# A change to a kernel

A Trainium2 kernel in raw Bass. Each change is traced through the code before it is run; then its result is given, and at the end why.

## The inputs

From the reference program:

~~~python
D_MODEL = 1024
BATCH = 1
SEQ = 1024
DEPTH = 1
DEC_BATCH = 8
DEC_SEQ = 8
PAST_LEN = 4096
PAGE_SIZE = 128
HEAD_DIM = 64
W_A = D_MODEL // 2
W_B = D_MODEL // 4
W_C = D_MODEL // 4
W_MIX = W_A + W_B + W_C
H_A = W_A // HEAD_DIM
KV_A = 2
REP_A = H_A // KV_A
Q_COLS = H_A * HEAD_DIM
KV_COLS = KV_A * HEAD_DIM
L_CMP = 32
SEL_BLOCK = 64
TOP_K = 16
N_LOCAL_FORCED = 2
FORCE_SCORE = 1.0e4
WINDOW = 512
WIN_QBLK = 128
SEL_QBLK = 64
CONV_B = 31
GN_GROUPS = 4
CONV_C = 4
LRU_BLOCKS = 4
LRU_BW = W_C // LRU_BLOCKS
LRU_C = 8.0
NUM_BUCKETS = 32
MAX_DISTANCE = 128
SM_SCALE = HEAD_DIM ** -0.5
EPS = 1e-6
NEG = -1e30
_SIZES = (Q_COLS, KV_COLS, KV_COLS, KV_COLS, KV_COLS, KV_COLS, KV_COLS, 3 * H_A, W_A, 2 * W_B, W_B, W_C, W_C)
D_IN = Q_COLS + 6 * KV_COLS + 3 * H_A + W_A + 3 * W_B + 2 * W_C
kernel_name = 'hymba_nsa_conformer_rglru_step'
~~~

The reference program's inputs, by name, type and shape:

~~~text
x_prompt: float32 [1, 1024, 1024]
x_sample: float32 [8, 8, 1024]
cache_cmp_k: float32 [1, 320, 128, 2, 64]
cache_cmp_v: float32 [1, 320, 128, 2, 64]
cache_sel_k: float32 [1, 320, 128, 2, 64]
cache_sel_v: float32 [1, 320, 128, 2, 64]
cache_win_k: float32 [1, 8, 512, 2, 64]
cache_win_v: float32 [1, 8, 512, 2, 64]
state_conv_b: float32 [1, 8, 30, 256]
state_conv_c: float32 [1, 8, 3, 256]
state_rglru: float32 [1, 8, 256]
page_table: int32 [8, 32]
rel_bias: float32 [32, 8]
g_pre: float32 [1, 1024]
g_post: float32 [1, 1024]
w_in: float32 [1, 1024, 3096]
w_out: float32 [1, 1024, 1024]
w_cmp_k: float32 [1, 32, 64]
w_cmp_v: float32 [1, 32, 64]
conv_b_w: float32 [1, 31, 256]
conv_b_b: float32 [1, 256]
gn_gain: float32 [1, 256]
gn_bias: float32 [1, 256]
w_pw_b: float32 [1, 256, 256]
conv_c_w: float32 [1, 4, 256]
conv_c_b: float32 [1, 256]
w_lru_a: float32 [1, 4, 64, 64]
b_lru_a: float32 [1, 256]
w_lru_x: float32 [1, 4, 64, 64]
b_lru_x: float32 [1, 256]
lru_lambda: float32 [1, 256]
~~~

## The kernel

This version passes the check below. Parts that the changes do not touch are left out, as marked.

~~~python
from contextlib import ExitStack
import numpy as np
import concourse.bass as bass
from concourse import mybir
F32 = mybir.dt.float32
I32 = mybir.dt.int32
ALU = mybir.AluOpType
ACT = mybir.ActivationFunctionType
X = mybir.AxisListType.X
P = 128
D = 1024
T = 1024
NB = 8
DS = 8
S = NB * DS
TOK = T + S
NT = T // P
KD = D // P
HD = 64
G = 2
R = 4
# ... lines 22 to 29 left out
NCB = PAST // L_CMP
# ... lines 31 to 127 left out
def program(nc, dram, outs, scratch):
    with ExitStack() as ctx:
# ... lines 130 to 142 left out
        FREE = at["proj"] + 6 * TOK
# ... lines 144 to 161 left out
        ident = c_("ident")
# ... lines 163 to 179 left out
        late = sb("late", [P, 1536])
# ... lines 181 to 190 left out
        PS = ctx.enter_context(nc.psum_tensor("PS", [P, 8 * 512], F32))
        def bank(b, n=1):
            return PS[:, 512 * b:512 * (b + n)]
# ... lines 194 to 215 left out
        SEM = {}
# ... lines 217 to 241 left out
        def act_strip(act):
            act.wait_ge(startup_evac, 4)
            act.dma_start(scratch["strip"], strip[0:H, :].rearrange("h (o c) -> h o c", o=1).to_broadcast([H, P, SKEW])).then_inc(strip_out, 16)
# ... lines 245 to 271 left out
        def pool_compress(pool):
            pool.wait_ge(rows_ready, 1)
            pool.wait_ge(ld_x[8], 16)
            for n in range(2 * NB):
                src = dram["cmp_k"] if n < NB else dram["cmp_v"]
                if n == NB:
                    pool.wait_ge(k_compressed, 1)
                    pool.dma_start(wcmp, dram["w_cmp_v"].to_broadcast([P, L_CMP * HD])).then_inc(ld_wcmp_v, 16)
# ... lines 280 to 284 left out
        def act_startup(act):
            for u in range(4):
                act.dma_start(rel[u * BUCKETS:(u + 1) * BUCKETS, 0:H], dram["rel_bias"]).then_inc(ld_rel, 16)
            act.dma_start(rel[:, H:2 * H], dram["rel_bias"][BUCKETS - 1:BUCKETS, :].to_broadcast([P, H])).then_inc(ld_rel, 16)
            act.dma_start(pages[:, :], dram["pages"]).then_inc(ld_pg, 16)
            act.dma_start(par[:, :], dram["parameters"]).then_inc(ld_par, 16)
            def loads():
# ... lines 292 to 296 left out
                act.dma_start(wcmp, dram["w_cmp_k"].to_broadcast([P, L_CMP * HD])).then_inc(ld_wcmp, 16)
# ... lines 298 to 303 left out
            for n in range(9):
# ... lines 305 to 307 left out
                act.activation(late[0:rows, 0:D], xn[0:rows, n, :], ACT.Square, accum_out=ssq[0:rows, n:n + 1]).then_inc(sq_done, 1)
# ... lines 309 to 313 left out
        def act_tables(act):
# ... lines 315 to 320 left out
            act.activation(strip[0:H, :], b[0:H, 0:SKEW], ACT.Copy, scale=-1.0).then_inc(startup_evac, 1)
# ... lines 322 to 364 left out
        def act_softplus(act):
# ... lines 366 to 368 left out
            act.activation(spl[:, 2:4], spl[:, 0:2], ACT.Exp, scale=-1.0).then_inc(a_done, 1)
# ... lines 370 to 372 left out
        def act_gates(act, k0, k1):
            for k, (c, t0, n) in enumerate(CC + CC):
                if k0 <= k < k1:
# ... lines 376 to 378 left out
                    bias = p_("b_a" if k < 6 else "b_x", c)
                    act.activation(dst, mail_bank(m)[:, 0:n], ACT.Sigmoid, bias=bias).then_inc(taken[m % 2], 1)
# ... lines 381 to 383 left out
        def act_decay(act, step):
            for c in range(2):
                if step == 0:
                    act.wait_ge(scan_in, c + 1)
                    act.activation(i_gate[c], r_gate(c), ACT.Tanh, scale=spl[:, 10 + c:11 + c]).then_inc(a_done, 1)
                    act.drain()
                    act.activation(r_gate(c), r_gate(c), ACT.Exp, scale=spl[:, 12 + c:13 + c]).then_inc(a_done, 1)
# ... lines 391 to 401 left out
        def act_swish(act):
            for c in range(2):
                act.wait_ge(norm_done, 6 + 3 * (c + 1))
                act.activation(conv[c], conv[c], ACT.Silu, scale=p_("gn_gain", c), bias=p_("gn_bias", c)).then_inc(silu_n, 1)
# ... lines 406 to 449 left out
        def dve_startup(dve):
# ... lines 451 to 455 left out
            def scale(n):
# ... lines 457 to 508 left out
        def dve_xc(dve):
            for s in range(2):
                dve.wait_ge(proj_sb[s], PORDER.index(2) + 1)
# ... lines 512 to 588 left out
        def dve_mean(dve, k0, k1):
            for k, (c, t0, n) in list(enumerate(CC))[k0:k1]:
# ... lines 591 to 596 left out
        def dve_var(dve, k0, k1):
            for k, (c, t0, n) in list(enumerate(CC))[k0:k1]:
# ... lines 599 to 604 left out
        def dve_normalise(dve):
            for k, (c, t0, n) in enumerate(CC):
# ... lines 607 to 619 left out
        def pe_tables(pe):
# ... lines 621 to 629 left out
            for c in range(2):
                pe.transpose(b[:, 384 + 24 * c:408 + 24 * c], states[0:24, 512 + c * P:512 + (c + 1) * P], ident[0:24, 0:24])
                last = pe.transpose(b[:, 432 + NB * c:440 + NB * c], states[0:NB, 768 + c * P:768 + (c + 1) * P], ident[0:NB, 0:NB])
            post(pe, M_TB, last)
            b = mail_bank(M_TB + 1)
            for c in range(2):
                for a in range(2):
                    last = pe.transpose(b[:, 240 * c + 120 * a:240 * c + 120 * (a + 1)],
                                        states[0:120, 256 * a + c * P:256 * a + (c + 1) * P], ident[0:120, 0:120])
# ... lines 639 to 648 left out
        def pe_startup(pe):
            pe.wait_ge(ld_cst, 16)
            def turn(n):
                pe.wait_ge(x_scaled, n + 1)
                rows = P if n < NT else S
                for h in range(2):
# ... lines 655 to 657 left out
                    for k in range(4):
                        kk = 4 * h + k
                        last = pe.transpose(bank(6 + m % 2)[:, k * P:k * P + rows], xn[0:rows, n, kk * P:(kk + 1) * P], ident[0:rows, 0:rows])
                    last.then_inc(x_turned, 1)
            def chunk(s, j):
# ... lines 663 to 665 left out
                for k in range(KD):
                    last = pe.matmul(bank(3 * s + j)[:, 0:n], ring[:, s, k * P:(k + 1) * P], xT[:, k, t0:t0 + n], start=(k == 0), stop=(k == KD - 1))
# ... lines 668 to 683 left out
        def pe_project(pe, n, q0=0, q1=6):
            for q in range(q0, q1):
# ... lines 686 to 690 left out
                for k in range(KD):
                    last = pe.matmul(bank(3 * s + j)[:, 0:w], ring[:, s, k * P:(k + 1) * P],
# ... lines 693 to 695 left out
        def pe_states_c(pe):
            for s in range(2):
                pe.wait_ge(proj_sb[s], PORDER.index(2) + 1)
            b = mail_bank(M_STC)
            bank_free(pe, M_STC)
            for c in range(2):
                x = proj[:, XC + c, :]
                pe.transpose(b[0:3, c * P:(c + 1) * P], x[:, T - 3:T], ident)
                last = pe.transpose(b[0:S, 256 + c * P:256 + (c + 1) * P], x[:, T:], ident)
            post(pe, M_STC, last)
        def pe_states_b(pe):
# ... lines 707 to 709 left out
            for c in range(2):
                pe.transpose(b[0:CB_W - 1, c * P:(c + 1) * P], uu[c][:, T - CB_W + 1:T], ident)
                last = pe.transpose(b[0:S, 256 + c * P:256 + (c + 1) * P], uu[c][:, T:], ident)
            post(pe, M_STB, last)
        def pe_gates(pe, k0, k1):
            if k0 == 0:
                pe.wait_ge(ld_wbc, 16)
                pe.wait_ge(uc_done, 1)
            for k, (c, t0, n) in list(enumerate(CC + CC))[k0:k1]:
# ... lines 719 to 721 left out
        def pe_mean(pe, k0, k1):
            pe.wait_ge(conv_done, 2)
            for k, (c, t0, n) in list(enumerate(CC))[k0:k1]:
# ... lines 725 to 727 left out
        def pe_var(pe, k0, k1):
            for k, (c, t0, n) in list(enumerate(CC))[k0:k1]:
# ... lines 730 to 741 left out
        def pe_last_states(pe):
# ... lines 743 to 745 left out
            for c in range(2):
                last = pe.transpose(mail_bank(m)[0:1 + NB, c * P:(c + 1) * P], i_gate[c][:, T - 1::DS], ident)
            post(pe, m, last)
        def pe_branch_gates(pe):
            pe.wait_ge(ld_wc, 16)
            pe.wait_ge(pads_done, 2)
            for j, (t0, n) in enumerate(CHUNKS):
# ... lines 753 to 759 left out
        def pe_turn_gates(pe):
            bank_free(pe, M_GT)
            pe.wait_ge(gates_sb, 3)
            for n in range(NT + 1):
                w = P if n < NT else S
                last = pe.matmul(mail_bank(M_GT)[0:w, n * 3 * H:(n + 1) * 3 * H], gates_t[:, n * P:n * P + w], c_("fold"), start=True, stop=True)
            post(pe, M_GT, last)
        def carve(a, n):
            return MAIN[:, a:a + n]
        X0 = at["xT"]
        NAT = [VS, VW, KC, VC, KS, KW]
        nat = carve(X0, 6 * 9 * P).rearrange("p (s n c) -> p s n c", s=6, n=9)
        oraw = carve(X0 + 2 * 9 * P, 2 * 4 * 512).rearrange("p (b c n) -> p b c n", b=2, c=4)
        a1 = X0 + 6 * 9 * P
        ptc = carve(a1, NT * G * P).rearrange("p (i g q) -> p i g q", i=NT, g=G)
        prob = carve(a1 + 2048, 4 * 512).rearrange("p (b g n) -> p b g n", b=2, g=G)
        probt = carve(a1 + 4096, 4 * 512).rearrange("p (b g n) -> p b g n", b=2, g=G)
        vb = carve(a1 + 6144, R * P).rearrange("p (r c) -> p r c", r=R)
        oo = carve(a1 + 6656, 2 * R * P).rearrange("p (b n) -> p b n", b=2)
        peaks_p = carve(a1 + 7680, 64).rearrange("p (b u) -> p b u", b=2)
# ... lines 780 to 786 stand in the diff
        vd = carve(X0, 2 * PAST).rearrange("p (b n) -> p b n", b=2)
        selectors = carve(at["proj"] + 2 * TOK, 4 * 3 * P)
        NEW = PAST
        NEW_W = PAST + 3 * DS
        SN = PAST + 4 * DS + WIN
        sd = carve(X0 + 8192, SN)
        a2 = X0 + 8192 + SN
        ptd2 = carve(a2, 2 * 512).rearrange("p (b n) -> p b n", b=2)
        assert a2 + 1024 <= FREE
        ktc = proj_flat[:, QT * TOK:QT * TOK + 2 * 1024].rearrange("p (a b n) -> p a b n", a=2, b=2)
        kw_d = diag[:, 0:4, :].rearrange("p h c -> p (h c)").rearrange("p (b n) -> p b n", b=2)
        vw_d = diag[:, 4:8, :].rearrange("p h c -> p (h c)").rearrange("p (b n) -> p b n", b=2)
        kct = late[:, 0:NB * P]
        scd = late[:, NB * P:NB * P + 4 * P].rearrange("p (a n) -> p a n", a=4)
# ... lines 801 to 806 left out
        mc, lc, top8 = extc_flat[:, 0:64], extc_flat[:, 64:128], extc_flat[:, 128:144]
        vn = cwb
        halves = carve(a1 + 8016, 256)
        pair4 = halves.rearrange("p (a n) -> p a n", a=4)
        kcn_flat = kcn[:, :, :].rearrange("p b c -> p (b c)")
        qbd = kcn_flat[:, 0:NB * Q].rearrange("p (b q) -> p b q", b=NB)
        vnt = kcn_flat[:, NB * Q:NB * Q + NB * 2 * DS]
        mask2 = kcn_flat[:, 640:768]
        osb, osb1 = kcn_flat[:, 768:896], kcn_flat[:, 896:960]
        gd = sb("gd", [P, 4, 3])
        sm = sb("sm", [P, 48])
        sms = [sm[:, :], proj_flat[:, (QT + 3) * TOK:(QT + 3) * TOK + 48]]
# ... lines 819 to 825 stand in the diff
            assert n not in SEM
            SEM[n] = sem(n)
        kw_ld, vw_ld, dp_sb, dv = [[sem(f"{n}{b}") for b in range(2)] for n in "kw_ld vw_ld dp_sb dv".split()]
        kd_ld, vd_ld = [[sem(f"{n}{b}") for b in range(4)] for n in "kd_ld vd_ld".split()]
        ld_wo = [sem("ld_wo0"), sem("ld_wo1")]
        xo_ld, y_st = [sem(f"xo_ld{b}") for b in range(3)], [sem(f"y_st{b}") for b in range(3)]
        def wait_projections(eng, i=NPROJ // 2):
            for s in range(2):
                eng.wait_ge(proj_sb[s], i)
        def pe_natural(pe):
            wait_projections(pe)
            for n in range(9):
                w = P if n < NT else S
                if n >= 2:
                    pe.wait_ge(SEM["nat_sb"], n - 1)
                b = bank(2 * (n % 2), 2)
                for s, c in enumerate(NAT):
                    last = pe.transpose(b[0:w, s * P:(s + 1) * P], proj[:, c, n * P:n * P + w], ident)
                last.then_inc(SEM["nat_ps"], 1)
        def act_natural(act):
            for n in range(9):
                w = P if n < NT else S
                act.wait_ge(SEM["nat_ps"], n + 1)
                o, i = nat[0:w, :, n, :], bank(2 * (n % 2), 2)[0:w, 0:6 * P].rearrange("p (s c) -> p s c", s=6)
# ... lines 850 to 852 left out
        def sp_natural(sp):
            for k, key in enumerate(("win_k", "win_v")):
                sp.dma_start(outs[11 + 2 * k][0, :, 0:WIN - DS].rearrange("b w g d -> b w (g d)"), dram[key][:, DS:, :]).then_inc(out_done, 16)
            wait_natural(sp)
            for s, o in ((2, 2), (3, 4), (4, 6), (0, 8)):
                sp.dma_start(outs[o][0, 0].rearrange("(n p) g d -> p n (g d)", p=P), nat[:, s, 0:NT, :]).then_inc(SEM["nat_out"], 16)
                sp.dma_start(outs[o + 1][0].rearrange("b t g d -> (b t) (g d)"), nat[0:S, s, 8, :]).then_inc(SEM["nat_out"], 16)
            for s, o in ((5, 10), (1, 12)):
                sp.dma_start(outs[o][0, 0].rearrange("(n p) g d -> p n (g d)", p=P), nat[:, s, NT - WIN // P:NT, :]).then_inc(SEM["nat_out"], 16)
                sp.dma_start(outs[o + 1][0, :, WIN - DS:].rearrange("b t g d -> b t (g d)"), nat[0:S, s, 8, :]).then_inc(SEM["nat_out"], 16)
        def dve_prompt_blocks(dve):
            wait_projections(dve, 8)
            q = proj[:, QT:QT + R, :]
            dve.tensor_scalar(q[:, :, 0:T], q[:, :, 0:T], -HD ** -0.5, None, ALU.mult)
            dve.tensor_scalar(q[:, :, T:], q[:, :, T:], HD ** -0.5, None, ALU.mult)
            dve.memset(kcb, 0.0)
            for k, (c, w) in enumerate(((KC, "wk"), (VC, "wv"))):
                wb = p_(w, 0, L_CMP).rearrange("p (o j) -> p o j", o=1).to_broadcast([P, T // L_CMP, L_CMP])
# ... lines 871 to 874 left out
                dve.tensor_reduce(kcs[:, k, :], prod, X, ALU.add)
            dve.drain()
            for g in range(G):
                dve.tensor_scalar(kcb[g * HD:(g + 1) * HD, g * 32:(g + 1) * 32], kcs[g * HD:(g + 1) * HD, 0, :], -1.0, None, ALU.mult)
            dve.tensor_copy(vc4.rearrange("p (r n) -> p r n", r=R), kcs[:, 1:2, :].to_broadcast([P, R, 32]))
            dve.drain().then_inc(SEM["kc_ready"], 1)
        def pe_prompt_blocks(pe):
            pe.wait_ge(SEM["kc_ready"], 1)
            bank_free(pe, M_VC)
            post(pe, M_VC, pe.transpose(mail_bank(M_VC)[:, 0:P], vc4, ident))
        def pe_prompt_scores(pe, m):
            bank_free(pe, m)
            s = mail_bank(m).rearrange("p (i r n) -> p i r n", i=2, r=R)
            for j in range(2):
                i = 2 * (m - M_PC) + j
                for r in range(R):
# ... lines 891 to 895 left out
        def dve_prompt_scores(dve, m):
            o = sc.rearrange("p (i g r n) -> p i g r n", i=NT, r=R, g=G)
            posted(dve, m)
            for j in range(2):
                i = 2 * (m - M_PC) + j
                s = mail_bank(m)[:, j * 256:(j + 1) * 256].rearrange("p (r g n) -> p g r n", r=R, g=G)
                b = cbias[:, :, 28 - 4 * i:60 - 4 * i].rearrange("p (g r) n -> p g r n", g=G)
                last = dve.tensor_tensor(o[:, i], s, b, ALU.add)
            last.then_inc(taken[m % 2], 1)
        def dve_prompt_cmp(dve):
            dve.wait_ge(taken[(M_PC + 3) % 2], (M_PC + 3) // 2 + 1)
            rows = sc.rearrange("p (h n) -> p h n", n=32)
            spread = lambda x: x.rearrange("p (h o) -> p h o", o=1).to_broadcast([P, 64, 32])
            dve.drain()
            dve.tensor_reduce(mc, rows, X, ALU.max)
# ... lines 911 to 914 left out
        def dve_prompt_norm(dve):
            rows = sc.rearrange("p (h n) -> p h n", n=32)
            spread = lambda x: x.rearrange("p (h o) -> p h o", o=1).to_broadcast([P, 64, 32])
            dve.wait_ge(SEM["cmp_exp"], 1)
            dve.tensor_reduce(lc, rows, X, ALU.add)
# ... lines 920 to 928 left out
        def act_prompt_exp(act):
            act.wait_ge(SEM["cmp_max"], 1)
            act.activation(sc, sc, ACT.Exp).then_inc(SEM["cmp_exp"], 1)
        def pe_prompt_turn(pe):
            pe.wait_ge(SEM["cmp_p"], 1)
            wait_natural(pe)
            for k in range(2 * NT):
                last = pe.transpose(bank(0, 4)[:, k * P:(k + 1) * P], sc[:, k * P:(k + 1) * P], ident)
            last.then_inc(SEM["cmp_pt_ps"], 1)
        def act_prompt_turn(act):
            act.wait_ge(SEM["cmp_pt_ps"], 1)
            flat = ptc.rearrange("p i g q -> p (i g q)")
            for h in range(2):
                act.activation(flat[:, h * T:(h + 1) * T], bank(2 * h, 2), ACT.Copy)
# ... lines 943 to 948 left out
        def pe_decode_keys(pe):
            pe.wait_ge(k_compressed, 1)
            for m in range(M_KT, M_KT + 2):
                bank_free(pe, m)
                for b in range(4):
                    last = pe.transpose(mail_bank(m)[:, b * P:(b + 1) * P], kcn[:, 4 * (m - M_KT) + b, :], ident)
# ... lines 955 to 962 left out
        def dve_decode_queries(dve):
# ... lines 964 to 966 left out
            for g in range(G):
                rows = slice(g * HD, (g + 1) * HD)
                for r in range(R):
                    dve.tensor_copy(qbd[rows].rearrange("p b (g t r) -> p b g t r", g=G, r=R)[:, :, g, :, r],
                                    proj[rows, QT + r, T:].rearrange("p (b t) -> p b t", b=NB))
            dve.drain().then_inc(SEM["qbd_ready"], 1)
        def dve_new_values(dve):
            wait_projections(dve, 10)
            for k, c in enumerate((VS, VW)):
# ... lines 976 to 995 left out
        def dve_decode_scores(dve):
            posted(dve, M_TG)
            hm = c_("head").rearrange("p (o h) -> p o h", o=1).to_broadcast([P, 12, H])
            dve.tensor_tensor(gtmp[:, :, :], mail_bank(M_TG)[:, 0:96].rearrange("p (a h) -> p a h", h=H), hm, ALU.mult).then_inc(taken[M_TG % 2], 1)
            dve.wait_ge(taken[M_TG % 2], M_TG // 2 + 1)
            dve.tensor_reduce(gd[:, :, :].rearrange("p a b -> p (a b)"), gtmp[:, :, :], X, ALU.add)
            posted(dve, M_DC)
            spread = lambda x: x.rearrange("p (a o) -> p a o", o=1).to_broadcast([P, 4, P])
            bias = dec_bias[:, 0:NCB].rearrange("p (o n) -> p o n", o=1).to_broadcast([P, 4, P])
            dve.tensor_tensor(scd, mail_bank(M_DC).rearrange("p (a n) -> p a n", a=4), bias, ALU.add).then_inc(taken[M_DC % 2], 1)
            dve.wait_ge(taken[M_DC % 2], M_DC // 2 + 1)
            dve.tensor_reduce(sm[:, 0:4], scd, X, ALU.max)
            dve.drain()
            dve.tensor_tensor(scd, scd, spread(sm[:, 0:4]), ALU.subtract).then_inc(SEM["dc_sub"], 1)
        def dve_decode_norm(dve):
            spread = lambda x: x.rearrange("p (a o) -> p a o", o=1).to_broadcast([P, 4, P])
            dve.wait_ge(SEM["dc_exp"], 1)
            dve.tensor_reduce(sm[:, 4:8], scd, X, ALU.add)
# ... lines 1014 to 1022 left out
        def act_decode_exp(act):
            act.wait_ge(SEM["dc_sub"], 1)
            act.activation(scd, scd, ACT.Exp).then_inc(SEM["dc_exp"], 1)
        def pe_importance(pe):
# ... lines 1027 to 1033 left out
            for pr in range(4):
                last = pe.transpose(mail_bank(M_DPT)[:, pr * P:(pr + 1) * P], scd[:, pr, :], ident)
# ... lines 1036 to 1052 left out
        def pe_masks(pe):
# ... lines 1054 to 1058 left out
            pe.wait_ge(SEM["vnt_ready"], 1)
            for h in range(2):
                m = M_VN + h
                bank_free(pe, m)
                for b in range(4):
                    last = pe.transpose(mail_bank(m)[0:2 * DS, b * P:(b + 1) * P], vnt[:, (4 * h + b) * 2 * DS:(4 * h + b + 1) * 2 * DS], ident)
                post(pe, m, last)
        def act_masks(act):
            posted(act, M_MASK)
            act.activation(halves, mail_bank(M_MASK)[:, 0:4 * NBLK], ACT.Copy).then_inc(taken[M_MASK % 2], 1)
            for h in range(2):
                posted(act, M_VN + h)
# ... lines 1071 to 1084 stand in the diff
                heads = 1 if nk_ == 3 else 4 // nk_
                for r0 in range(0, R, heads):
                    STEPS.append((i, c, br, k0, nk_, kind, r0, heads))
                PARTS.append((i, c, first, len(STEPS)))
            TILE_STEPS[i] = (first_step, len(STEPS))
            TILE_PARTS[i] = len(parts)
# ... lines 1091 to 1096 stand in the diff
        SECOND = set()
        while n < len(PARTS):
            i, c, a, b = PARTS[n]
            if b - a == 1 and n + 1 < len(PARTS) and PARTS[n + 1][3] - PARTS[n + 1][2] == 1:
                BATCH.append([a, a + 1])
                SECOND.add(n + 1)
                n += 2
            else:
                BATCH += [list(range(k, min(k + 2, b))) for k in range(a, b, 2)]
                n += 1
        B_OF = {k: b for b, ks in enumerate(BATCH) for k in ks}
        PART_OF = {k: n for n, p in enumerate(PARTS) for k in range(p[2], p[3])}
        def batch(b):
            return BATCH[b] if 0 <= b < len(BATCH) else []
        ROUND = [("s", k) for k in BATCH[0]]
        for b in range(len(BATCH)):
            ROUND += [("t", k) for k in BATCH[b]] + [("s", k) for k in batch(b + 1)]
        PLACE = {x: n for n, x in enumerate(ROUND)}
        def score_set(k, g):
            return bank(2 * (PLACE["s", k] % 3) + g)
        def turn_set(k, g):
            return bank(2 * (PLACE["t", k] % 3) + g)
        def values_bank(n):
            return bank(7 if n in SECOND else 6)
        def done_batch(i):
            return B_OF[TILE_STEPS[i][1] - 1]
        SLOTS = [(b, j) for b in range(1, len(BATCH) + 1) for j in range(len(BATCH[b - 1]))
                 if not any(PART_OF[k] in SECOND for k in BATCH[b - 1])]
        TAIL = len(BATCH) + 1
        SLOTS += [(TAIL, j) for j in range(2 * R)]
        SIDE, at_slot = [], 0
        for i in ORDER:
            for c in [None] + [PARTS[n][1] for n in range(FIRST_PART[i], LAST_PART[i] + 1)]:
                while SLOTS[at_slot][0] < done_batch(i) + (c is not None):
                    at_slot += 1
                SIDE.append((SLOTS[at_slot], i, "cmp" if c is None else "weight", c))
                at_slot += 1
        LAST_SIDE = {i: max(m for m, x in enumerate(SIDE) if x[1] == i) for i in ORDER}
        def dve_pairs_prepare(dve):
# ... lines 1136 to 1138 left out
            dve.wait_ge(taken[M_VC % 2], M_VC // 2 + 1)
            dve.drain()
            for r in range(R):
                dve.tensor_copy(vb[32 * r:32 * r + 32, r, :], vct[32 * r:32 * r + 32, :])
            dve.drain().then_inc(SEM["vb_ready"], 1)
        def act_pairs(act):
            def evac(k):
                for g in range(G):
                    n = width(k)
                    act.wait_ge(SEM["t_ps"], 2 * k + g + 1)
                    if k >= 2:
                        act.wait_ge(SEM["pv_ps"], k - 1)
# ... lines 1151 to 1162 stand in the diff
                act.activation(gap, gap, ACT.Exp).then_inc(SEM["stat_exp"], 1)
            for b, ks in enumerate(BATCH):
                for k in ks:
                    exp(k)
                for i in range(NT - 1, 3, -1):
                    if done_batch(i) == b:
                        join(i)
                for k in ks:
                    evac(k)
        def dve_pairs(dve):
            def peak(k):
                i, c, br, k0, nk_, kind, r0, heads = STEPS[k]
                n = width(k)
                dve.wait_ge(SEM["s_ps"], k + 1)
# ... lines 1177 to 1183 stand in the diff
                            v = s.rearrange("p (a n) -> p a n", a=2)
                            dve.tensor_tensor_reduce(v, v, diag[:, 0:h + 1:h, :], 1.0, BIG, ALU.add, ALU.min, m).then_inc(SEM["s_max"], 1)
                        else:
                            dve.tensor_tensor(s[:, n - 2 * P:], s[:, n - 2 * P:], diag[:, h, :], ALU.add)
                            dve.drain()
                            dve.tensor_reduce(m, s, X, ALU.min).then_inc(SEM["s_max"], 1)
                    else:
                        v = s.rearrange("p (h n) -> p h n", h=heads)
                        if kind == "near":
                            dve.tensor_tensor(v, v, diag[:, h:h + heads, 2 * P - nk_ * P:], ALU.add)
                            dve.drain()
                        if kind == "edge":
# ... lines 1196 to 1211 stand in the diff
            def gaps(i):
                pk, gp, w, top = views(i)
                dve.tensor_tensor(top, pk[:, :, 0, :], pk[:, :, 1, :], ALU.min)
                dve.drain()
                for f in range(2):
# ... lines 1217 to 1228 stand in the diff
                    dve.tensor_tensor(top, w[:, :, 0, :], w[:, :, 1, :], ALU.add)
                    dve.drain()
                    dve.reciprocal(lsum, lsum)
                    dve.drain()
                    dve.tensor_tensor(by_head, by_head, gate, ALU.mult)
                    dve.drain()
                    for f in range(2):
                        last = dve.tensor_tensor(w[:, :, f, :], gp[:, :, f, :], top, ALU.mult)
# ... lines 1237 to 1278 stand in the diff
            for m, (at_, i, kind, c) in enumerate(SIDE):
                if kind == "weight":
# ... lines 1281 to 1292 stand in the diff
                pe.wait_ge(SEM["side_sb"], m)
            behind = [n for n in SECOND if B_OF[PARTS[n][2]] + 1 < at_[0]]
            if behind:
                pe.wait_ge(SEM["o_sb2"], max(behind) + 1)
            if kind == "cmp":
                for r in range(R):
                    for g in range(G):
                        last = pe.matmul(bank(7)[g * HD:(g + 1) * HD, r * P:(r + 1) * P], vb[:, r, g * HD:(g + 1) * HD], ptc[:, i, g, :], start=True, stop=True)
            else:
                pe.wait_ge(SEM["w_ready"], ORDER.index(i) + 1)
# ... lines 1303 to 1309 stand in the diff
            for h in range(2):
                pe.wait_ge(taken[(M_VN + h) % 2], (M_VN + h) // 2 + 1)
            pe.wait_ge(SEM["vb_ready"], 1)
            def place_free(kind, k):
                n = PLACE[kind, k] - 3
                if n >= 0:
                    before, m = ROUND[n]
                    pe.wait_ge(SEM["p_sb"] if before == "s" else SEM["t_sb"], 2 * m + 2)
            def scores(k):
                i, c, br, k0, nk_, kind, r0, heads = STEPS[k]
                place_free("s", k)
                for h in range(heads):
                    for g in range(G):
                        rows = slice(g * HD, (g + 1) * HD)
                        last = pe.matmul(score_set(k, g)[:, h * nk_ * P:(h + 1) * nk_ * P], proj[rows, QT + r0 + h, i * P:(i + 1) * P],
                                         proj[rows, (KS, KW)[br], k0 * P:(k0 + nk_) * P], start=True, stop=True)
                last.then_inc(SEM["s_ps"], 1)
            def turn(k):
                for g in range(G):
                    pe.wait_ge(SEM["p_sb"], 2 * k + g + 1)
                    if g == 0:
                        place_free("t", k)
                    for e in range(width(k) // P):
                        last = pe.transpose(turn_set(k, g)[:, e * P:(e + 1) * P], prob[:, k % 2, g, e * P:(e + 1) * P], ident)
                    last.then_inc(SEM["t_ps"], 1)
            def values(k):
                i, c, br, k0, nk_, kind, r0, heads = STEPS[k]
                n = PART_OF[k]
                if k == PARTS[n][2]:
                    if n in SECOND:
                        pe.wait_ge(SEM["side_sb"], sum(x[0][0] <= B_OF[k] for x in SIDE))
                    else:
                        free = max((m for m in range(n) if m not in SECOND), default=-1)
                        pe.wait_ge(SEM["o_sb2"], free + 1) if free >= 0 else None
                for g in range(G):
                    pe.wait_ge(SEM["t_sb"], 2 * k + g + 1)
                for e in range(nk_):
                    for g in range(G):
                        p = probt[:, k % 2, g, 0:width(k)].rearrange("p (h e q) -> p h e q", h=heads, e=nk_)[:, :, e, :]
                        o = values_bank(n)[g * HD:(g + 1) * HD, r0 * P:(r0 + heads) * P].rearrange("p (h q) -> p h q", h=heads)
                        last = pe.matmul(o, nat[:, br, k0 + e, g * HD:(g + 1) * HD], p, start=(e == 0), stop=(e == nk_ - 1))
                last.then_inc(SEM["pv_ps"], 1)
            for k in BATCH[0]:
                scores(k)
            for b in range(TAIL + 1):
                for j, k in enumerate(batch(b - 1)):
                    values(k)
                    for m, item in enumerate(SIDE):
                        if item[0] == (b, j):
                            pe_side(pe, m)
                for k in batch(b):
                    turn(k)
                if b == len(BATCH) - 1:
                    pe_decode_keys_turn(pe, 0, 0)
                for k in batch(b + 1):
                    scores(k)
        TAIL_SIDES = [m for m, item in enumerate(SIDE) if item[0][0] == TAIL]
        NC = PAST // 512
        ROUNDS = 5
        QUARTERS = [(b2, g, 32 * (2 * b2 + g)) for b2 in range(2) for g in range(G)]
# ... lines 1370 to 1378 left out
        def keys_bank(b2):
            return bank(KEYS + b2)
        def turned_bank(c):
            return bank(TURNED + c % 2)
        def scores_bank(r, c):
            return bank(SCORED + k_no(r, c) % 2)
        def gather(p):
            o = bank(6 + p % 2)
            return o[:, 0:HD], o[:, HD:2 * HD], o[:, 2 * HD:3 * HD], o[:, 3 * HD:3 * HD + P], o[:, 3 * HD + P:3 * HD + P + 2 * DS]
# ... lines 1388 to 1407 left out
        def pool_decode(pool):
            pool.wait_ge(SEM["oz"], NT)
# ... lines 1410 to 1418 left out
        def sp_decode(sp):
# ... lines 1420 to 1422 left out
            sp.wait_ge(SEM["s_max"], 2 * NS)
# ... lines 1424 to 1445 left out
        def act_decode(act):
            def keys(r, c):
# ... lines 1448 to 1450 left out
                act.activation(ktc[:, k_no(r, c) % 2].rearrange("p b n -> p (b n)"), bank(KEYS, 2), ACT.Copy).then_inc(SEM["kt_sb"], 1)
            def exp(p, n):
# ... lines 1453 to 1458 left out
                act.activation(sd[:, a:b], sd[:, a:b], ACT.Exp, bias=sm[:, 40:41] if n < 5 else sm[:, 41:42],
                               accum_out=sm[:, 28 + n:29 + n] if n < 5 else sm[:, 43:44]).then_inc(SEM["ex_d"], 1)
            keys(0, 0)
            for rnd in range(ROUNDS):
                r, p = rnd, rnd - 1
                for c in range(NC + 1):
                    if p >= 0 and c in EXP_SLOT:
                        exp(p, EXP_SLOT[c])
                    if p == 0 and c == 0:
                        act.wait_ge(SEM["oz"], NT)
# ... lines 1469 to 1474 left out
        def dve_decode(dve):
# ... lines 1476 to 1478 left out
            def mask(r):
                dve.tensor_copy(mask2.rearrange("p (n k) -> p n k", k=2),
                                halves[:, r * NBLK:(r + 1) * NBLK].rearrange("p (n o) -> p n o", o=1).to_broadcast([P, NBLK, 2]))
                dve.drain()
            def peak(r, c):
                peaks = sms[r % 2][:, 16:16 + NC + 3]
                dve.wait_ge(SEM["sd_ps"], k_no(r, c) + 1)
                if r >= 1:
                    dve.wait_ge(SEM["dp_ps"], p_no(r - 1, c) + 1)
                s = scores_bank(r, c)
                if c < NC:
                    v = s.rearrange("p (j k) -> p j k", j=4)
                    e = v[:, :, P - NEAR:]
                    dve.tensor_tensor(e, e, near[:, 4 * c:4 * c + 4, :], ALU.add)
                    dve.drain()
                    m = mask2.rearrange("p (o k) -> p o k", o=1).to_broadcast([P, 4, P])
                    dve.tensor_tensor_reduce(sd[:, c * 512:(c + 1) * 512].rearrange("p (j k) -> p j k", j=4), v, m, 1.0, NEG,
                                             ALU.add, ALU.max, peaks[:, c:c + 1]).then_inc(SEM["sd_used"], 1)
                else:
                    dve.tensor_tensor_reduce(sd[:, NEW_W + DS:], s, win, 1.0, NEG, ALU.add, ALU.max, peaks[:, NC + 2:NC + 3]).then_inc(SEM["sd_used"], 1)
                    dve.drain()
                    dve.tensor_reduce(sms[r % 2][:, 41:42], peaks[:, NC + 1:], X, ALU.max, negate=True).then_inc(SEM["mx_win"], 1)
            def new_tokens(r):
# ... lines 1502 to 1506 left out
                dve.tensor_tensor(two, gather(r)[4].rearrange("p (k t) -> p k t", k=2),
                                  new.rearrange("p (o t) -> p o t", o=1).to_broadcast([P, 2, DS]), ALU.add)
                dve.drain()
                dve.tensor_reduce(peaks[:, NC:NC + 2], two, X, ALU.max)
                dve.drain()
                dve.tensor_reduce(sms[r % 2][:, 40:41], peaks[:, 0:NC + 1], X, ALU.max, negate=True).then_inc(SEM["mx_sel"], 1)
            def finish(p):
# ... lines 1514 to 1516 left out
                dve.tensor_reduce(sm[:, 42:43], sm[:, 28:33], X, ALU.add)
# ... lines 1518 to 1527 left out
                dve.tensor_tensor(osb.rearrange("p (k d) -> p k d", k=2), osb1.rearrange("p (o d) -> p o d", o=1).to_broadcast([P, 2, HD]),
                                  blocks.rearrange("p (o d) -> p o d", o=1).to_broadcast([P, 2, HD]), ALU.add).then_inc(SEM["o_sb"], 1)
            def gate(p):
                dve.wait_ge(SEM["ot_ps"], p + 1)
                for g in range(G):
                    rows = slice(g * HD, (g + 1) * HD)
                    o = gather(p)[3][rows].rearrange("p (b g t r) -> p g r b t", b=2, g=G, r=R)[:, g]
                    z = proj[rows, ZA:ZA + R, p * 2 * DS + T:(p + 1) * 2 * DS + T].rearrange("p r (b t) -> p r b t", b=2)
# ... lines 1536 to 1538 left out
            for rnd in range(ROUNDS):
# ... lines 1540 to 1542 left out
                for c in range(NC + 1):
                    if p == 0 and c == 1:
                        dve.wait_ge(SEM["oz"], NT)
# ... lines 1546 to 1554 left out
                    if c == 3 and p >= 1:
                        gate(p - 1)
                    if r < 4:
                        peak(r, c)
            finish(3)
            gate(3)
        def pe_decode_keys_turn(pe, r, c):
# ... lines 1562 to 1566 left out
            for b2 in range(2):
                src = kd[:, b2, c * 512:(c + 1) * 512] if c < NC else kw_d[:, b2, :]
                for j in range(4):
                    last = pe.transpose(keys_bank(b2)[:, j * P:(j + 1) * P], src[:, j * P:(j + 1) * P], ident)
# ... lines 1571 to 1575 left out
        def pe_decode(pe):
            def scores(r, c):
                if c == NC - 1:
                    if r == 0:
                        pe.wait_ge(SEM["side_sb"], len(SIDE))
                        pe.wait_ge(SEM["o_sb2"], len(PARTS))
# ... lines 1582 to 1591 left out
            def turn(p, c):
# ... lines 1593 to 1596 left out
                if c <= NC:
                    a = c * 512 if c < NC else NEW_W + DS
                    for j in range(4):
                        last = pe.transpose(turned_bank(c)[:, j * P:(j + 1) * P], sd[:, a + j * P:a + (j + 1) * P], ident)
# ... lines 1601 to 1635 left out
            def result(p):
                pe.wait_ge(SEM["o_sb"], p + 1)
                pe.transpose(gather(p)[3], osb, ident).then_inc(SEM["ot_ps"], 1)
# ... lines 1639 to 1686 left out
        def sp_output(sp):
            sp.wait_ge(SEM["oz"], NT)
            sp.dma_start(gpost, dram["g_post"].to_broadcast([P, D])).then_inc(SEM["ld_gp"], 16)
# ... lines 1690 to 1693 left out
            for h in range(2):
                sp.dma_start(gpost_s[S * h:S * (h + 1), :], dram["g_post"][:, h * 512:(h + 1) * 512].to_broadcast([S, 512])).then_inc(SEM["ld_gp"], 16)
# ... lines 1696 to 1740 left out
        def act_output(act):
            act.wait_ge(SEM["vused"], 8)
            for m, n in enumerate(OUT):
                for h in range(HALVES[m]):
# ... lines 1745 to 1747 left out
                    act.activation(junk, out_bank(m, h), ACT.Square, accum_out=sq).then_inc(SEM["y_sq"], 1)
                act.wait_ge(SEM["y_ms"], m + 1)
                act.activation(rstd[:, m:m + 1], rstd[:, m:m + 1], ACT.Sqrt).then_inc(SEM["y_rt"], 1)
        def dve_output(dve):
            dve.wait_ge(SEM["ld_gp"], 48)
            for m, n in enumerate(OUT):
# ... lines 1754 to 1759 left out
                if n == NT:
                    gain(0)
                    dve.wait_ge(SEM["y_fold"], 1)
                    dve.tensor_scalar(root, bank(TURNED)[:, 0:1], 1.0 / D, EPS, ALU.mult, ALU.add).then_inc(SEM["y_ms"], 1)
# ... lines 1764 to 2049 left out
~~~

## The check

Each version is built for the chip and then run in the instruction-level simulator with its race detector on. The run must end, and the outputs must be finite and agree with the reference within bounds. A version can fail by a data race, a semaphore race, a deadlock, NaN or inf, wrong values, a read of memory that it has not written, or a refusal by the build. The simulator fills memory that was never written with NaN and refuses most reads of bytes that still belong to an earlier tile. The race detector takes semaphore waits and drains, with what follows from them, as order. Queue order serves between TensorE's matmuls and transposes, except in the row-tile case below; on another engine it does not order a compute instruction's write after an earlier compute instruction's read, whatever the distance. It also counts as data races, when nothing orders them, two engines on one PSUM bank and 32-partition quadrant, reads included; two matmuls from different row tiles of one tiling mode into one bank and quadrant; and two Pool instructions in which different Q7 cores both read or both write the same 16 partitions, the cores being counted from each operand's start partition. A wait on an engine's compute instruction covers its earlier compute instructions. Most reads of SBUF or PSUM bytes last written under another tensor's name are refused, padding included.

## Change 1, to the kernel above

~~~diff
--- before.py
+++ after.py
@@ -780,7 +780,10 @@
         sums = carve(a1 + 7744, 64).rearrange("p (b u) -> p b u", b=2)
         gap, lsum, wgt = carve(a1 + 7808, 32), carve(a1 + 7840, 16), carve(a1 + 7856, 32)
         vct = carve(a1 + 7888, P)
-        assert a1 + 8272 <= FREE
+        wgt_s, peaks_s, sums_s = [carve(a1 + 8272 + 16 * n, 16) for n in range(3)]
+        oraw_s = late[:, 0:2 * 512].rearrange("p (c n) -> p c n", c=2)
+        oo_s = late[:, 2 * 512:3 * 512]
+        assert a1 + 8320 <= FREE
         sc = carve(at["proj"], 2048)
         kd = carve(0, 2 * PAST).rearrange("p (b n) -> p b n", b=2)
         wo = carve(0, KD * D).rearrange("p (k n) -> p k n", k=KD)
@@ -819,7 +822,7 @@
         topk = kcn_flat[:, 896:968]
         names = """bc_done nat_ps nat_sb nat_out kc_ready vb_ready cmp_max cmp_exp cmp_p cmp_pt_ps cmp_pt kct_sb
             qbd_ready dc_sub dc_exp dc_pair dc_p ld_sel topk_done vnt_ready za_silu
-            s_ps s_max p_sb t_ps t_sb pv_ps side_ps side_sb o_sb2 stat_gap stat_exp w_ready mixing oz
+            s_ps s_max p_sb t_ps t_sb pv_ps side_ps side_sb o_sb2 stat_gap stat_exp w_ready row_sum mixing oz
             kt_ps kt_sb dpair kused vused wkused wvused sd_ps sn_ps sd_used mx_sel mx_win ex_d dp_ps o_d o_sb ot_ps
             ld_gp y_ps y_sq y_ms y_rt y_gain y_fold y_out""".split()
         for n in names:
@@ -1071,14 +1074,27 @@
                 act.activation(vn[0:2 * DS, h * 512:(h + 1) * 512], mail_bank(M_VN + h)[0:2 * DS, :], ACT.Copy).then_inc(taken[(M_VN + h) % 2], 1)
         BIG = 3e38
         STEPS, TILE_STEPS, TILE_PARTS, PARTS = [], {}, {}, []
-        ORDER = list(range(NT - 1, -1, -1))
+        ORDER = [7, 0, 6, 1, 5, 2, 4, 3]
+        def before(i):
+            same = [n for n, x in enumerate(ORDER) if n < ORDER.index(i) and ((x < 4 and i < 4) or (x >= 4 and i >= 4 and x % 2 == i % 2))]
+            return max(same, default=-1) + 1
+        def raw(i, c):
+            return oraw_s[:, c, :] if i < 4 else oraw[:, i % 2, c, :]
+        def mixed(i):
+            return oo_s if i < 4 else oo[:, i % 2, :]
+        def peaks_of(i):
+            return peaks_s if i < 4 else peaks_p[:, i % 2, :]
+        def sums_of(i):
+            return sums_s if i < 4 else sums[:, i % 2, :]
+        def weights_of(i):
+            return wgt_s if i < 4 else wgt
         for i in ORDER:
             first_step = len(STEPS)
             if i < 4:
                 parts = [(0, 0, i + 1, "near"), (1, 0, i + 1, "near")]
             else:
                 parts = [(0, 0, i - 3, "far"), (0, i - 3, 4, "near"), (1, i - 4, 1, "edge"), (1, i - 3, 4, "near")]
-            order = [0, 1, 3, 2] if i in (5, 7) else [2, 0, 1, 3] if i == 6 else [2, 1, 3, 0] if i == 4 else [0, 1]
+            order = [0, 1] if i < 4 else [0, 1, 3, 2] if i % 2 else [2, 0, 1, 3]
             for c in order:
                 br, k0, nk_, kind = parts[c]
                 first = len(STEPS)
@@ -1091,6 +1107,7 @@
         NS = len(STEPS)
         FIRST_PART = {i: next(n for n, p in enumerate(PARTS) if p[0] == i) for i in ORDER}
         LAST_PART = {i: max(n for n, p in enumerate(PARTS) if p[0] == i) for i in ORDER}
+        SUMMED = [k for k in range(NS) if STEPS[k][7] == R]
         def width(k):
             return STEPS[k][4] * STEPS[k][7] * P
         BATCH, n = [], 0
@@ -1151,12 +1168,17 @@
                     act.activation(probt[:, k % 2, g, 0:n], turn_set(k, g)[:, 0:n], ACT.Copy).then_inc(SEM["t_sb"], 1)
             def exp(k):
                 i, c, br, k0, nk_, kind, r0, heads = STEPS[k]
+                if k - 2 in SUMMED:
+                    act.wait_ge(SEM["row_sum"], SUMMED.index(k - 2) + 1)
                 for g in range(G):
                     act.wait_ge(SEM["s_max"], 2 * k + g + 1)
                     for h in range(heads):
                         u = c * 8 + (r0 + h) * 2 + g
+                        if heads == R:
+                            last = act.activation(prob[:, k % 2, g, h * P:(h + 1) * P], score_set(k, g)[:, h * P:(h + 1) * P], ACT.Exp, scale=-1.0, bias=peaks_of(i)[:, u:u + 1])
+                            continue
                         last = act.activation(prob[:, k % 2, g, h * nk_ * P:(h + 1) * nk_ * P], score_set(k, g)[:, h * nk_ * P:(h + 1) * nk_ * P],
-                                              ACT.Exp, scale=-1.0, bias=peaks_p[:, i % 2, u:u + 1], accum_out=sums[:, i % 2, u:u + 1])
+                                              ACT.Exp, scale=-1.0, bias=peaks_of(i)[:, u:u + 1], accum_out=sums_of(i)[:, u:u + 1])
                     last.then_inc(SEM["p_sb"], 1)
             def join(i):
                 act.wait_ge(SEM["stat_gap"], 8 - i)
@@ -1177,7 +1199,7 @@
                 for g in range(G):
                     s = score_set(k, g)[:, 0:n]
                     u0 = c * 8 + r0 * 2 + g
-                    m = peaks_p[:, i % 2, u0:u0 + 2 * heads - 1:2]
+                    m = peaks_of(i)[:, u0:u0 + 2 * heads - 1:2]
                     h = 1 + g * R + r0
                     if heads == 1 and kind == "near":
                         if n == 512:
@@ -1196,16 +1218,24 @@
                             dve.tensor_tensor(v, v, c_("winmask").rearrange("p (o n) -> p o n", o=1).to_broadcast([P, heads, P]), ALU.add)
                             dve.drain()
                         dve.tensor_reduce(m, v, X, ALU.min).then_inc(SEM["s_max"], 1)
+            def row_sums(k):
+                i, c, br, k0, nk_, kind, r0, heads = STEPS[k]
+                dve.wait_ge(SEM["p_sb"], 2 * k + 2)
+                for g in range(G):
+                    u = c * 8 + g
+                    last = dve.tensor_reduce(sums_of(i)[:, u:u + 2 * R - 1:2], prob[:, k % 2, g, :].rearrange("p (h n) -> p h n", h=R), X, ALU.add)
+                last.then_inc(SEM["row_sum"], 1)
+                dve.drain()
             def part_out(n):
                 i, c, first, end = PARTS[n]
                 dve.wait_ge(SEM["pv_ps"], end)
                 if n == 0:
                     dve.wait_ge(SEM["nat_out"], 16 * N_NAT)
-                if n == FIRST_PART[i] and i < NT - 2:
-                    dve.wait_ge(SEM["oz"], ORDER.index(i) - 1)
-                dve.tensor_copy(oraw[:, i % 2, c, :], values_bank(n)).then_inc(SEM["o_sb2"], 1)
+                if n == FIRST_PART[i] and before(i) > 0:
+                    dve.wait_ge(SEM["oz"], before(i))
+                dve.tensor_copy(raw(i, c), values_bank(n)).then_inc(SEM["o_sb2"], 1)
             def views(i):
-                pk = peaks_p[:, i % 2, :].rearrange("p (b f u) -> p b f u", b=2, u=8)
+                pk = peaks_of(i).rearrange("p (b f u) -> p b f u", b=2, u=8)
                 gp = gap.rearrange("p (b f u) -> p b f u", b=2, u=8)
                 w = wgt.rearrange("p (b f u) -> p b f u", b=2, u=8)
                 return pk, gp, w, lsum.rearrange("p (b u) -> p b u", b=2)
@@ -1217,12 +1247,12 @@
                     last = dve.tensor_tensor(gp[:, :, f, :], top, pk[:, :, f, :], ALU.subtract)
                 last.then_inc(SEM["stat_gap"], 1)
             def weights(i):
-                pk, gp, w, top = views(i)
-                l = sums[:, i % 2, 0:8 * TILE_PARTS[i]]
+                l = sums_of(i)[:, 0:8 * TILE_PARTS[i]]
                 gate = gate_n[:, i, H:3 * H].rearrange("p (b g r) -> p b r g", b=2, g=G)
                 by_head = lsum.rearrange("p (b r g) -> p b r g", b=2, g=G)
                 dve.wait_ge(SEM["p_sb"], 2 * TILE_STEPS[i][1])
                 if i >= 4:
+                    pk, gp, w, top = views(i)
                     dve.wait_ge(SEM["stat_exp"], 8 - i)
                     dve.tensor_tensor(wgt, gap, l, ALU.mult)
                     dve.drain()
@@ -1237,42 +1267,49 @@
                 else:
                     dve.reciprocal(lsum, l)
                     dve.drain()
-                    last = dve.tensor_tensor(wgt[:, 0:16].rearrange("p (b r g) -> p b r g", b=2, g=G), by_head, gate, ALU.mult)
+                    last = dve.tensor_tensor(wgt_s.rearrange("p (b r g) -> p b r g", b=2, g=G), by_head, gate, ALU.mult)
                 last.then_inc(SEM["w_ready"], 1)
             def side(m):
                 at_, i, kind, c = SIDE[m]
                 dve.wait_ge(SEM["side_ps"], m + 1)
                 if kind == "cmp":
-                    if i < NT - 2:
-                        dve.wait_ge(SEM["oz"], ORDER.index(i) - 1)
-                    dve.tensor_copy(oo[:, i % 2, :], bank(7)).then_inc(SEM["side_sb"], 1)
+                    if before(i) > 0:
+                        dve.wait_ge(SEM["oz"], before(i))
+                    dve.tensor_copy(mixed(i), bank(7)).then_inc(SEM["side_sb"], 1)
                 else:
-                    o = oraw[:, i % 2, c, :]
+                    o = raw(i, c)
                     dve.tensor_tensor(o, o, bank(7), ALU.mult).then_inc(SEM["side_sb"], 1)
             dve.wait_ge(strip_in, 16)
             wait_natural(dve)
-            for k in BATCH[0]:
-                peak(k)
+            peak(BATCH[0][0])
             for b in range(TAIL + 1):
-                for j, k in enumerate(batch(b - 1)):
-                    if k + 1 == PARTS[PART_OF[k]][3]:
-                        part_out(PART_OF[k])
-                        dve.drain()
-                    for m, item in enumerate(SIDE):
-                        if item[0] == (b, j):
-                            side(m)
+                for j in range(2):
+                    if j < len(batch(b - 1)):
+                        k = batch(b - 1)[j]
+                        if k + 1 == PARTS[PART_OF[k]][3]:
+                            part_out(PART_OF[k])
+                            dve.drain()
+                        for m, item in enumerate(SIDE):
+                            if item[0] == (b, j):
+                                side(m)
+                    if j == 0:
+                        for k in batch(b)[1:]:
+                            peak(k)
+                        for i in ORDER:
+                            if i >= 4 and done_batch(i) == b:
+                                dve.drain()
+                                gaps(i)
                 for m, item in enumerate(SIDE):
                     if item[0][0] == b == TAIL:
                         side(m)
+                for k in batch(b):
+                    if k in SUMMED:
+                        row_sums(k)
                 for i in ORDER:
                     if done_batch(i) == b:
                         weights(i)
-                for k in batch(b + 1):
+                for k in batch(b + 1)[:1]:
                     peak(k)
-                for i in ORDER:
-                    if i >= 4 and done_batch(i) - 1 == b:
-                        dve.drain()
-                        gaps(i)
         def pool_pairs(pool):
             pool.wait_ge(SEM["za_silu"], 2)
             added = 0
@@ -1281,12 +1318,12 @@
                     pool.wait_ge(SEM["side_sb"], m + 1)
                     if added:
                         pool.wait_ge(SEM["mixing"], added)
-                    pool.tensor_tensor(oo[:, i % 2, :], oo[:, i % 2, :], oraw[:, i % 2, c, :], ALU.add).then_inc(SEM["mixing"], 1)
+                    pool.tensor_tensor(mixed(i), mixed(i), raw(i, c), ALU.add).then_inc(SEM["mixing"], 1)
                     added += 1
                     if m == LAST_SIDE[i]:
                         pool.wait_ge(SEM["mixing"], added)
                         z = proj[:, ZA:ZA + R, i * P:(i + 1) * P]
-                        pool.tensor_tensor(z, oo[:, i % 2, :].rearrange("p (r q) -> p r q", r=R), z, ALU.mult).then_inc(SEM["oz"], 1)
+                        pool.tensor_tensor(z, mixed(i).rearrange("p (r q) -> p r q", r=R), z, ALU.mult).then_inc(SEM["oz"], 1)
         def pe_side(pe, m):
             at_, i, kind, c = SIDE[m]
             if m > 0:
@@ -1303,7 +1340,7 @@
                 for r in range(R):
                     for g in range(G):
                         u = c * 8 + 2 * r + g
-                        last = pe.matmul(bank(7)[g * HD:(g + 1) * HD, r * P:(r + 1) * P], wgt[:, u:u + 1].to_broadcast([P, HD]), ident, start=True, stop=True)
+                        last = pe.matmul(bank(7)[g * HD:(g + 1) * HD, r * P:(r + 1) * P], weights_of(i)[:, u:u + 1].to_broadcast([P, HD]), ident, start=True, stop=True)
             last.then_inc(SEM["side_ps"], 1)
         def pe_pairs(pe):
             pe.wait_ge(SEM["cmp_pt"], 1)
~~~

### Trace

1. Diff by hunk.
   - Carve: adds `wgt_s`, `peaks_s`, `sums_s` (16 columns each from a1+8272), and puts `oraw_s` and `oo_s` in `late`. The bound becomes a1+8320.
   - Names: adds semaphore `row_sum`.
   - Order: `ORDER = [7,0,6,1,5,2,4,3]`, new part orders, and helpers `before`, `raw`, `mixed`, `peaks_of`, `sums_of`, `weights_of`.
   - `SUMMED`: steps with heads == 4.
   - `exp`: a wait on `row_sum`, and no `accum_out` when heads == R.
   - `peak` and `views`: use the helper buffers.
   - New `row_sums`. `part_out`, `weights` and `side` use the helpers, and `part_out` and `side` wait `oz >= before(i)`.
   - DVE main loop: the first peak of a batch moves to the end of the previous trip, the others go between j=0 and j=1, and gaps moves with them.
   - Pool and `pe_side` use the helpers.

2. Steps and parts, by hand. Tile 7 has steps 0-3 (n0), 4-7 (n1), 8-11 (n2) and 12 (n3, edge). Tile 0 has nk=1 and heads=4: step 13 (n4) and step 14 (n5). Tile 6 has step 15 (n6, edge), 16-19 (n7), 20-23 (n8) and 24-27 (n9). Tile 1 has 28-29 and 30-31. Tile 5 has 32-33, 34-37, 38-41 and 42 (n15). Tile 2 has 43-46 and 47-50. Tile 4 has 51 (n18), 52 (n19), 53-56 and 57-60. Tile 3 has 61-64 and 65-68. NS=69.

3. Batches. n0 to n2 give b0-b5. n3 and n4 are single-step parts, so b6=[12,13] and `SECOND` gets n4. n5 and n6 are single too, so b7=[14,15] and `SECOND` gets n6. Then b8=[16,17], and so on up to b14=[28,29], b15=[30,31], b16=[32,33], b21=[42], b26=[51,52] with n19 in `SECOND`, and the last is b34=[67,68]. TAIL=36. Two consecutive batches, 6 and 7, now both end in a `SECOND` part.

4. Sides. `SLOTS` leaves out b=7 and b=8, since batches 6 and 7 hold `SECOND` parts, and b=27. done_batch(7)=6, so tile 7's cmp takes (6,0). Its weight sides need b>=7 and take (9,0), (9,1), (10,0), (10,1). Tile 0 takes (11,0), (11,1), (12,0). Tile 6, done in batch 13, takes (13,0) and then (14,0) to (15,1).

5. Can `row_sum` deadlock? SUMMED=[12,13,14,15,51,52]. `exp(14)` waits for row_sum>=1, given by `row_sums(12)` in DVE trip 6. That call waits p_sb>=26, and ACT's `exp(12)` needs only `peak(12)` from the end of trip 5. `exp(13)` needs `peak(13)`, which stands in trip 6 ahead of row_sums. `exp(53)` waits for 5, given in trip 26. No cycle.

6. Can `join` deadlock? ACT trip 6 runs exp 12 and 13, then `join(7)` with stat_gap>=1. DVE trip 6 reaches `gaps(7)` after part j=0 and side (6,0). PE needs t_sb of batch 5 for those, and ACT gave it in trip 5. The big tiles still go 7,6,5,4, so `8 - i` counts 1 to 4. Closed.

7. Are the shared small buffers reused too early? `wgt_s` is rewritten by `weights(1)` in trip 15, and tile 0's last side is at trip 12. `wgt` is rewritten by `weights(6)` in trip 13, and tile 7's last side is at trip 10. DVE has itself waited `side_ps` for each, which orders the PE reads. `raw` for tile 1 waits oz>=2, that is tiles 7 and 0. For tile 6, before=0 and its half i%2=0 is fresh.

8. `late` holds `kct` (0:1024) and `scd` (1024:1536), and the new buffers cover both. These are views of one tensor, so names do not change. The lines reading `kct` are left out. `pe_pairs` waits on the later mails M_VN, and part_out(4) follows its value matmuls. Nothing printed contradicts that order.

9. The PSUM banks of values. `values_bank(n)` is `bank(7 if n in SECOND else 6)`. Thus n4 (step 13) and n6 (step 15) both use bank 7. PE trip 7 runs values(12), values(13), turn(14), turn(15), scores(16), scores(17). PE trip 8 runs values(14), then values(15). Which line holds values(15) until DVE has copied bank 7 for n4?
   - `if n in SECOND: pe.wait_ge(SEM["side_sb"], sum(x[0][0] <= B_OF[k] for x in SIDE))`: B_OF[15]=7, and only the slot (6,0) counts, so side_sb>=1. DVE gives that in trip 6, ahead of part_out(4).
   - values(14) belongs to n5, where `free` = max over non-SECOND m<5 = 3, so o_sb2>=4. That covers part_out(3). part_out(4) is the fifth increment.
   - No `pe_side` stands at b=7 or b=8, so its `behind` wait does not help.

10. Does an indirect chain cover it? DVE trip 7 goes part_out(3), drain, `peak(15)` (the `batch(b)[1:]` block), then j=1 with part_out(4), then `row_sums(14)`, `row_sums(15)`, `weights(0)`, `peak(16)`. values(15) waits t_sb>=32, from ACT's `evac(15)`. That needs t_ps of step 15, pv_ps>=14 (values(13) itself) and, through `exp(15)`, s_max>=32 from `peak(15)`, issued ahead of part_out(4). `exp(15)` also waits row_sum>=2, given in DVE trip 6. ACT trip 7 has no join, since done_batch of tile 0 is 7 but only tiles >= 4 join. The `place_free` waits before turn(15), scores(16) and scores(17) look only at p_sb and t_sb of steps up to 15, from ACT. `peak(16)`, the first s_max after part_out(4), is needed only by `exp(16)` in ACT trip 8, after evac(15). No chain exists.

11. So DVE's `dve.tensor_copy(raw(0, 0), bank 7)` waits pv_ps>=14 and reads all 128 partitions of bank 7, while PE's values(15) writes the same bank with start=True, with no order between them. The Trainium skill's PSUM page says that TensorE and VectorE on one bank and quadrant at once collide. Here the bytes are the same as well, so n6's values could replace tile 0's output before the copy.

12. Other places: n19 in b26 has no adjacent `SECOND` batch. Its values wait counts the tile 2 sides at (26,0) and (26,1), which DVE performs after part_out(6). No further fault there. `row_sums` reads fp32 SBUF and writes a strided SBUF view; legal. Its reuse of prob by exp(k+2) is guarded by the `row_sum` wait.

13. Weighing: no deadlock, unwritten read or space fault follows from the printed lines. The unordered pair on bank 7 is missing an order edge in every schedule, so the race detector should report it even if timing keeps the numbers right. The forecast is a data race, between values(15) on TensorE and part_out(4) on VectorE.

Verdict before the run: it fails with a data race (chance of passing: 4 in 100).

### Result

The version failed with a data race.

~~~text
PsumBankConflict: PSUM bank conflict (core 0): PE WRITE(PS) and the earlier DVE READ(PS) both use PSUM bank 7, partitions 0-31, and nothing orders them: the earlier instruction is DVE instruction #618 and engine PE is only synchronized with DVE instructions through #617.
Prior Instruction I-3064 : DVE TensorCopy wait:S[pv_ps]>=14 out=[dt.float32@late_set:[[1536, 128], [1, 512]]] in=[dt.float32@PS_set+3584:[[4096, 128], [1, 512]]]  update:S[o_sb2]++1
Current Instruction I-5423 :  PE Matmult wait:S[t_sb]>=32 out=[dt.float32@PS_set+3584:[[4096, 64], [1, 512]]] in=[dt.float32@main_set+20224:[[43008, 128], [1, 512]], dt.float32@main_set+9600:[[43008, 128], [1, 64]]] start_tensor_calc=True stop_tensor_calc=True tile_size=(128, 64) tile_position=(0, 0) 
~~~

## Trying a fix

Steps 9 to 11 found this fault. The earlier DVE TensorCopy on pv_ps>=14 is part_out(4) reading bank 7, and the PE Matmult on t_sb>=32 is values(15). The SECOND branch lacks a wait on o_sb2 for the previous SECOND part, here at least 5.

~~~diff
--- before.py
+++ after.py
@@ -1376,4 +1376,6 @@
                     if n in SECOND:
                         pe.wait_ge(SEM["side_sb"], sum(x[0][0] <= B_OF[k] for x in SIDE))
+                        held = max((m for m in SECOND if m < n), default=-1)
+                        pe.wait_ge(SEM["o_sb2"], held + 1) if held >= 0 else None
                     else:
                         free = max((m for m in range(n) if m not in SECOND), default=-1)
~~~

It should pass. values(15) now waits o_sb2>=5, which is part_out(4) in DVE trip 7. That copy needs only pv_ps>=14 from PE trip 7, and the peak(15) ahead of it needs scores(15) from PE trip 6, so no cycle forms. For n19 the wait is o_sb2>=7, long past. Later bank 7 sides are held by `behind`. The remaining risk is a hidden fault, chiefly in left-out lines that use `late`. Chance of passing: 80 in 100.

The patched version passed the check.

The pass confirms that the added `o_sb2` wait removes the reported conflict and brings no deadlock; the patched version was not run on a chip. It cures the fault with a real order edge: n6's first value matmul now starts only after part_out(4). For n19 the new wait asks for a count passed long before. The printed code shows no other place to mend.

## Why change 1 failed

The check decides it: two engines on one PSUM bank and quadrant need an order edge, reads included. The kernel before the change had the same wait lines in `values`. Its descending order paired n3/n4, n11/n12 and n22/n23, never in adjacent batches, so the `side_sb` counts covered each earlier copy. On a chip the lines are exposed whenever timing lets the two accesses meet.

The trace in hindsight. The forecast was right. Steps 9 and 10 decided it: they named the bank, both accesses and their waits. Recounting batches, `SLOTS`, the `SECOND` set {4, 6, 19}, `place_free` and the `oz` counts gives the trace's figures. Step 5 miscounts one list: step 42, tile 5's edge part, also has four heads, so `SUMMED` is [12,13,14,15,42,51,52]. `exp(44)` therefore waits for `row_sum`>=5, given in trip 21, and `exp(53)` waits for 6, not 5, given in trip 26. Its conclusion of no cycle still holds, and the indices for steps 12 to 15 that step 10 uses are right. Step 1 misreads one move: the first peak of a batch already stood at the end of the previous trip and stays there, and only the second peak and `gaps` move into the batch's own trip. Steps 5, 6 and 10 use the right places. Step 8 rested on left-out lines for readers of `kct`. The patched version's pass, with only this wait added, settles for the simulator the doubts of steps 5 to 8 and 12 about `row_sum`, `join`, the small buffers and `late`. The trace named no second fault, and none showed.

To carry over. When tiles or parts are reordered and their PSUM bank follows from batching, recompute which successive parts share a bank. For each pair, find the wait, direct or through a chain of waits, that holds the later write until the earlier copy is done, checking that its count includes that copy and not merely the instruction before it.
